# A change to a kernel

A Trainium2 kernel in raw Bass. Each change is traced through the code before it is run; then its result is given, and at the end why.

## The inputs

From the reference program:

~~~python
D_MODEL = 1024
BATCH = 1
SEQ = 256
DEPTH = 1
LRU_WIDTH = 1024
LRU_BLOCKS = 16
LRU_BLOCK_W = LRU_WIDTH // LRU_BLOCKS
CONV_WIDTH = 4
LRU_C = 8.0
HEAD_DIM = 64
N_Q_HEADS = 16
N_KV_HEADS = 4
Q_PER_KV = N_Q_HEADS // N_KV_HEADS
ATTN_WIDTH = N_Q_HEADS * HEAD_DIM
KV_WIDTH = N_KV_HEADS * HEAD_DIM
WINDOW = 128
BLOCK = 128
ROPE_THETA = 10000.0
D_FF = 2816
MACARON_SCALE = 0.5
NORM_EPS = 1e-6
MASK_VALUE = -1e30
IN_WIDTH = 2 * LRU_WIDTH + ATTN_WIDTH + 2 * KV_WIDTH + 2 * D_MODEL
IN_SPLITS = (
    LRU_WIDTH,
    2 * LRU_WIDTH,
    2 * LRU_WIDTH + ATTN_WIDTH,
    2 * LRU_WIDTH + ATTN_WIDTH + KV_WIDTH,
    2 * LRU_WIDTH + ATTN_WIDTH + 2 * KV_WIDTH,
    2 * LRU_WIDTH + ATTN_WIDTH + 2 * KV_WIDTH + D_MODEL,
)
DEPTH_2 = 2
CONV_WIDTH_2 = 512
CONV_GROUPS = 8
CONV_K = 3
MLA_HEADS = 8
MLA_Q_LORA = 256
MLA_KV_LORA = 128
MLA_NOPE = 64
MLA_ROPE = 32
MLA_V = 64
MLA_QK = MLA_NOPE + MLA_ROPE
DIL_PATTERNS = ((128, 1), (512, 4), (2048, 16))
DIL_HEADS = 8
def setup_inputs(seed=0):
    out = dict(first_inputs(seed))
    for name, value in second_inputs(seed + 1).items():
        if name != "x":
            out[name + "_2"] = value
    return out
def setup_inputs(seed=0):
    import zlib
    import numpy as np
    out = dict(_drawn_inputs(seed))
    spreads = {}
    factors = {'lru_b_a': 8.0,
     'lru_b_x': 8.0,
     'attn_sinks': 2.697,
     'ffn2_post_g': 3.133,
     'norm_g_2': 4.304,
     'b_gate_2': 4.319,
     'conv_b_2': 25.754,
     'q_a_norm_g_2': 8.0,
     'kv_a_norm_g_2': 8.0,
     'mla_q_norm_g_2': 8.0,
     'mla_k_norm_g_2': 8.0,
     'dil_q_norm_g_2': 30.447,
     'dil_k_norm_g_2': 30.14}
    for name, (base, spread) in spreads.items():
        noise = np.random.default_rng([zlib.crc32(name.encode()), seed]).standard_normal(out[name].shape)
        drawn = base * np.exp(spread * noise) if base else spread * noise
        out[name] = jnp.asarray(drawn.astype(out[name].dtype))
    for name, factor in factors.items():
        out[name] = (out[name] * factor).astype(out[name].dtype)
    return out
~~~

## The kernel

This version passes the check below. Parts that the changes do not touch are left out, as marked.

~~~python
import math
from contextlib import ExitStack
import concourse.bass as bass
import numpy as np
from concourse import mybir
F32 = mybir.dt.float32
F32R = mybir.dt.float32r
ALU = mybir.AluOpType
ACT = mybir.ActivationFunctionType
AX = mybir.AxisListType
P = 128
SEQ = 256
# ... lines 13 to 19 left out
TILE = 1024
RAW = 4
# ... lines 22 to 68 left out
        at, after = layer_at(layer), layer_at(layer + 1)
# ... lines 70 to 78 left out
        at, s = min(free)
# ... lines 80 to 105 left out
        self.eng, self.sem, self.n = eng, sem, 0
# ... lines 107 to 135 left out
def block_program(nc, x, x_feat, weights, consts, params1, gains, lru_w, layer_params, gate_bias, out):
    ctx = ExitStack()
    with ctx:
        def sb(name, shape, dt=F32, align=32):
            return ctx.enter_context(nc.sbuf_tensor(name, shape, dt, align_bytes=align))
        def sem(name):
            return ctx.enter_context(nc.semaphore(name))
        raw = sb("raw", [P, RAW, TILE])
# ... lines 144 to 187 left out
        gain_row = view(1024, D)
        lru_blocks = view(0, 2, KD, P)
        par = view(2048, N_B1)
        half_bias = view(2152, 2 * KD)
        c4 = view(2168, KD)
        soft = view(2176, 6, KD)
        sink_exp = view(2224, TOK * Q_HEADS)
        kv_tok = view(2304, TOK, 512)
        q_t = view(3328, KD, SEQ)
        k_t = view(5376, KV_HEADS // 2, SEQ)
        gate_t = view(5888, 2, TOK, D)
        xb = view(9984, KD, XB_W)
        xc = view(12064, KD, SEQ)
        lru_a = view(14112, KD, SEQ)
        lru_i = view(16160, KD, SEQ)
        lru_e = view(18208, KD, SEQ)
        q_tok = view(14112, TOK, D)
        lru_tl = view(9984, KD, SEQ)
        gelu = norm[:, :, :].rearrange("p t (f s) -> p (t f) s", s=SEQ)
        merged1 = view(18208, TOK, D)
        merge_tmp1 = view(14112, TOK, 512)
        ff_t = view(9984, TOK, FF_STEP)
        ff_a = view(9984 + 512, TOK, FF_STEP)
        lp = view(0, N_LP)
        dil_v = view(256, DIL_GROUPS, TOK, 512)
        dil_q = view(3328, 4 * DIL_GROUPS, SEQ)
        dil_k = view(6400, 4 * DIL_GROUPS, SEQ)
        mla_v = view(9472, TOK, 512)
        y_feat = view(10496, 4, SEQ)
        ga_t = view(11520, 3, TOK, D)
        qk = view(11520, TOK, 2 * MLA_HEADS, QK)
        qk_sq = view(14592, TOK, 2 * MLA_HEADS, QK)
        mla_t = view(17664, 2 * MLA_HEADS, SEQ)
        conv_in = view(17664 + 1024, 4, SEQ + CONV2 - 1)
        a_c = view(17664, 4, SEQ)
        a_y = view(17664 + 2056, 4, SEQ)
        a_z = view(17664, 4, SEQ)
        merged2 = view(17664, TOK, D)
        merge_tmp2 = view(17664 + 2048, TOK, 512)
        ff_b = view(11008, TOK, FF_STEP)
        pre_rows = [None, view(3328, D), view(2304, D), view(5888, D), view(9472, D)]
        def slot(t):
            s = SLOT_OF[t]
            if s < BASE_SLOTS:
                return w_hi[:, s, :], w_lo[:, s, :]
            if s >= BASE_SLOTS + 4:
                return tail_hi[:, s - BASE_SLOTS - 4, :], tail_lo[:, s - BASE_SLOTS - 4, :]
            hi, lo, f = ((y2_hi, y2_lo, 4), (y2_hi, y2_lo, 0), (y1_hi, y1_lo, 4), (y1_hi, y1_lo, 0))[s - BASE_SLOTS]
            return [v[:, f:f + 4, :].rearrange("p f s -> p (f s)") for v in (hi, lo)]
        psum = ctx.enter_context(nc.psum_tensor("psum", [P, 8, 512], F32))
        def gate_bank(i, tok):
            return (0, 1, 3)[(2 * i + tok) % 3]
        def gate_tile(base, i):
            return base + 6 * i - 2 if i else base
        def first_feat(k):
            at = (k % 4) * SEQ
            return norm[:, k // 4, at:at + SEQ]
        def first_pair(q):
            at = (q % 2) * 2 * SEQ
            return norm[:, q // 2, at:at + 2 * SEQ]
        def sums_of(u):
            qt, heads = UNITS1[u]
            lo = qt * Q_HEADS + min(heads)
            return lo, lo + len(heads)
        def norm_count(n, tok, b):
            return 4 * n + 2 * tok + b + 1 if n else b + 1
        def hidden_count(f, i, toks):
            return (FF_STEPS + 1) * f + i + 1 + (toks[0] if len(toks) == 1 else 0)
        def pair(fill):
            return psum[:, 2 * (fill % 2):2 * (fill % 2) + 2, :]
        def strided(v):
            return v.rearrange("p (a r) -> p r a", r=STRIDE)
        def grouped(v):
            return v.rearrange("p (r a) -> p r a", r=STRIDE)
        def second_half(fill):
            return pair(fill).rearrange("p b n -> p (b n)")
        def wide(b, n):
            return psum[:, b:8, :].rearrange("p b n -> p (b n)")[:, 0:n]
        HEAD_BANKS = [(6, 0, 0), (7, 4, 0), (6, 0, 1), (7, 4, 1)]
        def head_bank(e):
# ... lines 268 to 274 stand in the diff
        hi_ready = sem("hi_ready")
        lo_ready = sem("lo_ready")
        weights_used = sem("weights_used")
        x_loaded = [sem(f"x_loaded{i}") for i in range(TOK)]
        feat_loaded = [sem(f"feat_loaded{i}") for i in range(KD // 2)]
        first_gain_loaded = sem("first_gain_loaded")
        ident_loaded = sem("ident_loaded")
        params_loaded = sem("params_loaded")
        small_loaded = sem("small_loaded")
        gain_loaded = sem("gain_loaded")
        layer_loaded = sem("layer_loaded")
        bias_loaded = sem("bias_loaded")
        x_ready = sem("x_ready")
        x_stored = sem("x_stored")
        power_set = sem("power_set")
        mean_ready = sem("mean_ready")
        act_step = sem("act_step")
        dve_step = sem("dve_step")
        squares_ready = sem("squares_ready")
        rstd_ready = sem("rstd_ready")
        idle_operand = sem("idle_operand")
        first_rows_done = sem("first_rows_done")
        norm_turned = sem("norm_turned")
        norm_hi = sem("norm_hi")
        norm_lo = sem("norm_lo")
        post_squares = sem("post_squares")
        post_rstd = sem("post_rstd")
        swish_tanh = sem("swish_tanh")
        scale_ready = sem("scale_ready")
        hidden_ready = sem("hidden_ready")
        hidden_turned = sem("hidden_turned")
        hidden_hi = sem("hidden_hi")
        hidden_lo = sem("hidden_lo")
        act_freed = sem("act_freed")
        dve_freed = sem("dve_freed")
        scores_ready = sem("scores_ready")
        max_ready = sem("max_ready")
        exp_done = sem("exp_done")
        probs_normed = sem("probs_normed")
        sums_inverted = sem("sums_inverted")
        probs_scaled = sem("probs_scaled")
        probs_turned = sem("probs_turned")
        probs_act = sem("probs_act")
        probs_dve = sem("probs_dve")
        values_ready = sem("values_ready")
        values_read = sem("values_read")
        fold_ready = sem("fold_ready")
        abs_exp = sem("abs_exp")
        rope_ready = sem("rope_ready")
        qk_turned = sem("qk_turned")
        q_copied = sem("q_copied")
        k_copied = sem("k_copied")
        edge_cleared = sem("edge_cleared")
        conv_begun = sem("conv_begun")
        conv_done = sem("conv_done")
        lru_loaded = sem("lru_loaded")
        gate_squashed = sem("gate_squashed")
        q_copied_b = sem("q_copied_b")
        sink_done = sem("sink_done")
        half_swish = sem("half_swish")
        ri_ready = sem("ri_ready")
        tl_ready = sem("tl_ready")
        decay_ready = sem("decay_ready")
        decay_squared = sem("decay_squared")
        gelu_squared = sem("gelu_squared")
        gelu_arg = sem("gelu_arg")
        gelu_tanh = sem("gelu_tanh")
        gelu_ready = sem("gelu_ready")
        sqrt_arg = sem("sqrt_arg")
        sqrt_done = sem("sqrt_done")
        lru_lo = sem("lru_lo")
        heads_hi = sem("heads_hi")
        heads_lo = sem("heads_lo")
        merged_ready = sem("merged_ready")
        merged_turned = sem("merged_turned")
        merged_hi = sem("merged_hi")
        merged_lo = sem("merged_lo")
        lora_squares = sem("lora_squares")
        lora_rstd = sem("lora_rstd")
        lora_ready = sem("lora_ready")
        lora_turned = sem("lora_turned")
        lora_hi = sem("lora_hi")
        lora_lo = sem("lora_lo")
        dil_squares = sem("dil_squares")
        dil_sums = sem("dil_sums")
        dil_rstd = sem("dil_rstd")
        dil_normed = sem("dil_normed")
        dil_turned = sem("dil_turned")
        dil_copied = sem("dil_copied")
        up_copied = sem("up_copied")
        mla_squares = sem("mla_squares")
        mla_sums = sem("mla_sums")
        mla_rstd = sem("mla_rstd")
        mla_ready = sem("mla_ready")
        mla_turned = sem("mla_turned")
        mla_copied = sem("mla_copied")
        silu_tanh = sem("silu_tanh")
        ya_ready = sem("ya_ready")
        ya_hi = sem("ya_hi")
        ya_lo = sem("ya_lo")
        FILLS1 = "AAAAA" + "AA" + "AA" + "A" + "AA" + "AAA" + "VVVV"
        (F_KV, F_Q0, F_Q1, F_XB0, F_XB1, F_GATE0, F_GATE1, F_R0, F_I0, F_GL0, F_R1, F_I1, F_GL1, F_GA0,
         F_GA1, F_PL0, F_PL1, F_PA0, F_PA1) = range(19)
        FILLS2 = "AAA" + "AA" + "AAAAAAA" + "VV" + "AVVV" + "VVVVVV" + "VVVVVV"
        FREED = {"A": act_freed, "V": dve_freed}
        def freed(fill, layer=None):
            fills = FILLS1 if layer is None else FILLS2
            who = fills[fill]
            n = fills[:fill + 1].count(who)
            if layer is None:
                return FREED[who], n
            return FREED[who], At(FILLS1.count(who) + n, layer, FILLS2.count(who))
        def fill_of(chunk):
            return chunk if chunk < 3 else chunk + 2
        def chunk_at(base, chunk):
            return base + (4 * chunk if chunk < 3 else 4 * chunk + 3)
        block = ctx.enter_context(nc.Block())
        @block.sync
        def _(sp):
# ... lines 394 to 402 stand in the diff
            done = TOK * (2 + LAYERS)
            sp.wait_ge(x_ready, done + 1)
            sp.dma_start(out[0:P, :], res[:, 0, :]).then_inc(x_stored, 16)
            for h in range(2):
                part = slice(512 * h, 512 * (h + 1))
                sp.wait_ge(x_ready, done + 2 + h)
                sp.dma_start(out[P:2 * P, part], res[:, 1, part]).then_inc(x_stored, 16)
            sp.wait_ge(x_stored, 16 * 3)
        @block.gpsimd
        def _(pool):
            pool.memset(power[:, :], -0.5).then_inc(power_set, 1)
            pool.wait_ge(power_set, 1)
            jobs = 0
            def inverse_root(at, n, width, done, factor=1.0):
                nonlocal jobs
                jobs = jobs + 1
                pool.tensor_scalar(mean[:, 0:n], squares[:, at:at + n],
                                   1.0 / (width * factor ** 2), EPS / factor ** 2,
                                   ALU.mult, ALU.add).then_inc(mean_ready, 1)
                pool.wait_ge(mean_ready, jobs)
                pool.tensor_tensor(rstd[:, at:at + n], mean[:, 0:n], power[:, 0:n], ALU.pow).then_inc(done, 1)
            def pre_root(n, tok):
                pool.wait_ge(squares_ready, TOK * n + tok + 1)
                inverse_root(tok, 1, D, rstd_ready)
                pool.wait_ge(rstd_ready, TOK * n + tok + 1)
            def post_root(n, tok):
                pool.wait_ge(post_squares, TOK * n + tok + 1)
                inverse_root(2 + tok, 1, D, post_rstd, (0.5, 1.0, 0.5)[n])
                pool.wait_ge(post_rstd, TOK * n + tok + 1)
            for tok in range(TOK):
                pre_root(0, tok)
            for n in range(3):
                for tok in range(TOK):
                    post_root(n, tok)
                    pre_root(n + 1, tok)
            for l in range(LAYERS):
                if l:
                    for tok in range(TOK):
                        pre_root(3 + l, tok)
                def dil(j):
                    pool.wait_ge(dil_sums, At(j + 1, l, 6))
                    inverse_root(8 + 16 * (j % 2), 16, HEAD, dil_rstd)
                    pool.wait_ge(dil_rstd, At(j + 1, l, 6))
                pool.wait_ge(lora_squares, At(1, l, 1))
                inverse_root(4, 2, 256, lora_rstd)
                pool.wait_ge(lora_rstd, At(1, l, 2))
                inverse_root(6, 2, 128, lora_rstd)
                pool.wait_ge(lora_rstd, At(2, l, 2))
                for j in range(6):
                    dil(j)
                    if j in (2, 3):
                        pool.wait_ge(mla_sums, At(j - 1, l, 2))
                        inverse_root(40 + 16 * (j - 2), 16, QK, mla_rstd)
                        pool.wait_ge(mla_rstd, At(j - 1, l, 2))
        @block.scalar
        def _(act):
            step = Steps(act, act_step)
            next_tile = 0
# ... lines 461 to 467 stand in the diff
                for _ in range(most):
                    if next_tile < ALL_TILES and FREE_AT[next_tile] <= done:
                        split_hi(next_tile)
                        next_tile += 1
            def pre_square(n, tok):
                if n == 0:
                    act.wait_ge(x_loaded[tok], 16)
                else:
                    act.wait_ge(x_ready, TOK * (n - 1) + tok + 1)
                junk = (probs, probs_t)[tok if n == 0 else 0][:, :] if n in (0, 2) else norm[:, tok, :]
                act.activation(junk, res[:, tok, :], ACT.Square,
                               accum_out=squares[:, tok:tok + 1]).then_inc(squares_ready, 1)
            def post_square(n, tok, last):
                if tok == 0:
                    act.wait_ge(first_rows_done, n + 1)
                else:
                    act.wait_ge(weights_used, last)
                act.activation(norm[:, tok, :], wide(4 + 2 * tok, D), ACT.Square,
                               accum_out=squares[:, 2 + tok:3 + tok]).then_inc(post_squares, 1)
            def x_copy(n, tok):
                for b in range(2):
                    act.wait_ge(norm_turned, 4 * (n - 1) + 2 * tok + b + 1)
                    act.activation(x_hi[:, 4 * b:4 * b + 4, tok * P:(tok + 1) * P],
                                   psum[:, 4 + 2 * tok + b, :].rearrange("p (k s) -> p k s", s=P), ACT.Copy
                                   ).then_inc(norm_hi, 1)
            def first_copy(q):
                act.wait_ge(feat_loaded[q], 16)
                for k in (2 * q, 2 * q + 1):
                    ins = act.activation(x_hi[:, k, :], first_feat(k), ACT.Copy, scale=first_gain[:, k:k + 1])
                ins.then_inc(norm_hi, 1)
            def load_pre(n):
                act.dma_start(pre_rows[n], gains[2 + n, :, :]).then_inc(pre_loaded[n], 16)
            def bank_copies(dst, f0, src, scale, done):
                for b in range(2):
                    act.activation(dst[:, f0 + 2 * b:f0 + 2 * b + 2, :].rearrange("p f s -> p (f s)"),
                                   src[:, 512 * b:512 * (b + 1)], ACT.Copy, scale=scale).then_inc(done, 1)
            def load_gain(n):
                act.dma_start(gain_row, gains[n, :, :]).then_inc(gain_loaded, 16)
            def load_layer(l):
                act.dma_start(lp, layer_params[l, :, :]).then_inc(layer_loaded, 16)
            def swish(f, i, tok, base):
                if tok == 0:
                    act.wait_ge(gate_done, FF_STEPS * f + i + 1)
                else:
                    act.wait_ge(weights_used, gate_tile(base, i) + 4)
                n = 2 * (FF_STEPS * f + i) + tok
                if i:
                    act.wait_ge(half_swish, n - 1)
                else:
                    act.wait_ge(scale_ready, 2 * (TOK * f + tok) + 1)
                act.activation(ff_t[:, tok, :], psum[:, gate_bank(i, tok), 0:FF_STEP], ACT.Tanh,
                               scale=ff_scale[:, tok:tok + 1]).then_inc(swish_tanh, 1)
            def hidden_copy(f, i, toks):
                act.wait_ge(hidden_turned, hidden_count(f, i, toks))
                cols = slice(toks[0] * P, (toks[-1] + 1) * P)
                h = 2 * (i % 2)
                act.activation(y1_hi[:, h:h + 2, cols], psum[:, 2, :].rearrange("p (a s) -> p a s", s=SEQ)[:, :, cols],
                               ACT.Copy).then_inc(hidden_hi, 1)
            def block1_scales():
                act.wait_ge(params_loaded, 16)
                act.wait_ge(small_loaded, 16)
                step.link(act.activation(soft[:, 0, :], par[:, B_LAM:B_LAM + KD], ACT.Abs))
                act.activation(soft[:, 1, :], soft[:, 0, :], ACT.Exp, scale=-1.0).then_inc(abs_exp, 1)
            def ffn(f, base):
                if f == 1:
                    swish(1, 0, 0, base)
                    refill(base, 2)
                    x_copy(2, 1)
                    load_gain(2)
                    load_layer(0)
                    load_pre(3)
                refill(base + 1)
                if f == 0:
                    swish(0, 0, 0, base)
                refill(base + 2)
                swish(f, 0, 1, base)
                refill(base + 4)
                swish_first = f == 1
                if swish_first:
                    swish(f, 1, 0, base)
# ... lines 548 to 783 left out
            for l in range(LAYERS):
# ... lines 785 to 811 left out
                def dil_copy(j):
# ... lines 813 to 820 left out
                    elif g:
# ... lines 822 to 962 left out
        def _(dve):
            step = Steps(dve, dve_step)
            next_tile = 0
            def split_lo(t):
                hi, lo = slot(t)
                dve.wait_ge(hi_ready, t + 1)
                dve.tensor_tensor(lo, raw[:, t % RAW, :], hi.bitcast(F32), ALU.subtract).then_inc(lo_ready, 1)
# ... lines 970 to 1611 left out
        def _(pe):
# ... lines 1613 to 1620 left out
            def rows_product(t, tok, xs, ks, width, out_of, first, last, rows=None):
# ... lines 1622 to 1628 left out
                if tok == 0:
                    pe.wait_ge(lo_ready, t + 1)
# ... lines 1631 to 1647 left out
            def dense_features(t, q, out_):
# ... lines 1649 to 1655 left out
                pe.wait_ge(lo_ready, t + 1)
# ... lines 1657 to 1868 left out
            for c in range(2, MIX_CHUNKS - 1):
# ... lines 1870 to 1886 left out
                for q in range(4):
# ... lines 1888 to 1896 left out
                    elif 3 <= c <= 6:
                        dense_features(t + q, q, pair(chunk_fill[c]))
                    elif c < 15:
# ... lines 1900 to 1902 left out
                    elif c == 15 and q == 0:
# ... lines 1904 to 1933 left out
            for l in range(LAYERS):
# ... lines 1935 to 1944 left out
                def dil_items(qt, heads, g):
# ... lines 1946 to 1948 left out
                    for res in range(STRIDE if g else 1):
                        for n in [m + half * b for m in range(half) for b in range(2)]:
# ... lines 1951 to 1961 left out
                            elif g == 1:
# ... lines 1963 to 2029 left out
                for c in range(2, LAYER_CHUNKS):
# ... lines 2031 to 2034 left out
                    for q in range(4):
                        if 10 <= c <= 15:
                            dense_features(t + q, q, pair(fill))
                        elif 8 <= c <= 9:
# ... lines 2039 to 2149 left out
    for at in (xbr, gate, g_lru, g_attn):
# ... lines 2151 to 2168 left out
        for at in [dq + 1024] + [dk + 512 * g for g in range(3)] + [dv + 512 * g for g in range(3)] + [
                b_z, c_z, a_c, a_x, a_b, a_z] + [gates + 512 * g for g in range(GATE_CHUNKS)]:
# ... lines 2171 to 2189 left out
    at = C_DIL
# ... lines 2191 to 2200 left out
    for at, half in ((C_ROPE1, HALF), (C_ROPE2, ROPE2 // 2)):
# ... lines 2202 to 2208 left out
def kernel(**inputs):
# ... lines 2210 to 2238 left out
    arrays = {
        "x": named["x"].reshape(SEQ, D),
        "x_feat": named["x"].reshape(SEQ, KD // 2, 2, P).transpose(1, 3, 2, 0).reshape(KD // 2, P, 2 * SEQ), "weights": weight_tiles(named), "consts": constants(named["ffn1_pre_g"][0]),
# ... lines 2242 to 2251 left out
~~~

## The check

Each version is built for the chip and then run in the instruction-level simulator with its race detector on. The run must end, and the outputs must be finite and agree with the reference within bounds. A version can fail by a data race, a semaphore race, a deadlock, NaN or inf, wrong values, a read of memory that it has not written, or a refusal by the build. The simulator fills memory that was never written with NaN and refuses most reads of bytes that still belong to an earlier tile.

## Change 1, to the kernel above

~~~diff
--- before.py
+++ after.py
@@ -268,7 +268,8 @@
             bank, f0, tok = HEAD_BANKS[e]
             return (psum[:, bank, :].rearrange("p (f q) -> p f q", q=P),
                     (slice(None), slice(f0, f0 + 4), slice(tok * P, (tok + 1) * P)))
-        raw_loaded = [sem(f"raw_loaded{i}") for i in range(RAW)]
+        raw_loaded = [sem(f"raw_loaded{i}") for i in range(RAW // 2)]
+        first_loaded = [sem(f"first_loaded{i}") for i in range(RAW)]
         pre_loaded = [sem(f"pre_loaded{i}") for i in range(5)]
         gate_done = sem("gate_done")
         pre_scaled = sem("pre_scaled")
@@ -394,9 +395,13 @@
             for t in range(ALL_TILES):
                 if t < KD // 2:
                     sp.dma_start(first_pair(t), x_feat[t, :, :]).then_inc(feat_loaded[t], 16)
-                if t >= RAW:
-                    sp.wait_ge(lo_ready, t - RAW + 1)
-                sp.dma_start(raw[:, t % RAW, :], weights[t, :, :]).then_inc(raw_loaded[t % RAW], 16)
+                at = t % RAW
+                if t < RAW:
+                    sp.dma_start(raw[:, at, :], weights[t, :, :]).then_inc(first_loaded[t], 16)
+                elif t % 2 == 0:
+                    sp.wait_ge(lo_ready, t - RAW + 2)
+                    sp.dma_start(raw[:, at:at + 2, :], weights[t:t + 2, :, :].rearrange("t p n -> p t n")
+                                 ).then_inc(raw_loaded[at // 2], 16)
                 if t == 3:
                     for tok in range(TOK):
                         sp.dma_start(res[:, tok, :], x[tok * P:(tok + 1) * P, :]).then_inc(x_loaded[tok], 16)
@@ -461,7 +466,10 @@
             def split_hi(t):
                 if FREE_AT[t]:
                     act.wait_ge(weights_used, FREE_AT[t])
-                act.wait_ge(raw_loaded[t % RAW], 16 * (t // RAW + 1))
+                if t < RAW:
+                    act.wait_ge(first_loaded[t], 16)
+                else:
+                    act.wait_ge(raw_loaded[t % RAW // 2], 16 * (t // RAW))
                 act.activation(slot(t)[0], raw[:, t % RAW, :], ACT.Copy).then_inc(hi_ready, 1)
             def refill(done, most=2):
                 nonlocal next_tile
~~~

### Trace

1. The hunks in order.
   - Hunk 1: `raw_loaded` shrinks from 4 to 2 semaphores, and a new list `first_loaded` of 4 appears.
   - Hunk 2 (SP queue): tiles 0 to 3 load singly and signal `first_loaded[t]`. From tile 4 on, even `t` loads tiles `t` and `t+1` in one DMA into `raw[:, at:at+2, :]`, after `lo_ready >= t-RAW+2`, and signals `raw_loaded[at // 2]`. Odd `t` issues no weight load.
   - Hunk 3 (ScalarE): `split_hi` waits on `first_loaded[t]` for `t < 4`, otherwise on `raw_loaded[t % RAW // 2]` at `16 * (t // RAW)`.

2. Semaphore budget. The change nets two more semaphores. The printed list holds well under 150 names, lists included. The Trainium skill gives 256 per NeuronCore. There is room.

3. Index and count of the wait. Python evaluates `t % RAW // 2` as `(t % 4) // 2`.
   - t=4: index 0, value 16. t=5: index 0, value 16.
   - t=6 and t=7: index 1, value 16.
   - t=8 and t=9: index 0, value 32. t=100 and t=101: index 0, value 400.
   On the issuing side, t=4 adds 16 to index 0, t=6 adds 16 to index 1 and t=8 brings index 0 to 32. For t=100 the pairs on index 0 are 4, 8, ..., 100, which is 25 loads, or 400. First, middle and late values agree.

4. Are tiles 0 to 3 counted twice or missed? They increment only `first_loaded[0..3]`, each once by 16, and `split_hi` waits for 16 on the same index. `raw_loaded` starts at zero at tile 4, which explains the dropped `+ 1`. Nothing is missed.

5. Does the pair overwrite a slot still being read? Pair t=4 writes slots 0 and 1, which hold tiles 0 and 1. The wait is `lo_ready >= 2`. `split_lo` increments `lo_ready` once per tile, on the VectorE instruction that reads `raw[:, t % RAW, :]`, so 2 means tiles 0 and 1 have been subtracted. ScalarE's read of the same bytes precedes, because `split_lo` opens with `dve.wait_ge(hi_ready, t + 1)`. For t=6 the wait is 4: tiles 2 and 3. For t=8 it is 6: tiles 4 and 5. In general the count `t-2` covers tiles up to `t-3`, exactly the later slot's old owner. Both readers are closed.

6. Can a wait on `raw_loaded[0]` be met by two loads in flight? The Trainium skill warns that two DMAs in flight on one semaphore can make an intermediate count pass early. Pair t=8 is issued only after `lo_ready >= 6`. That needs `lo(5)`, hence `hi_ready >= 6`, hence ScalarE's wait for 16 on index 0 has passed for tiles 4 and 5. The pair at t=4 has posted its whole 16 before the next load on index 0 begins. Pairs 4 and 6 may overlap, but they use different semaphores. The suspicion ends at that chain.

7. Does VectorE need its own load wait? `split_lo` reads `raw` after `hi_ready >= t+1`, and that increment sits on the ScalarE instruction that waited for the load. It never named `raw_loaded`, so the printed lines have no old name with index 2 or 3 left behind.

8. Is the DMA operand legal and of matching shape? The destination is [128, 2, 1024], with partition in dim 0, and `at` is 0 or 2, so `at:at+2` stays inside 4 slots. The source `weights[t:t+2]` is [2, 128, 1024], rearranged to [128, 2, 1024]; its last dim stays contiguous. Tile `t` lands in slot `at` and tile `t+1` in slot `at+1`, matching `(t+1) % RAW` for even `t`. The partition step stays in dim 0 on the SBUF side, as the Trainium skill requires. Descriptor counts are small: 256 runs of 4 KiB across 16 engines.

9. Is the last pair whole? An odd `ALL_TILES` would leave only one tile for `weights[t:t+2]` against a destination of two. Its definition is left out. The visible pieces point to an even total. An FFN advances six tiles a step (`base + 6 * i - 2`), and 2816/256 = 11 steps give 66. Mixing chunks hold four tiles. `chunk_at` adds 3 extra tiles per layer, an odd number, but `DEPTH_2 = 2` layers make 6. No printed line gives an odd tile.

10. Can the later wait close a cycle? Tile t=4 formerly needed `lo(0)` and now needs `lo(1)`. In general an even tile `t` needs `lo(t-3)` rather than `lo(t-4)`, while an odd tile `t` still needs `lo(t-4)`. The look-ahead that ScalarE has over VectorE thus falls from four tiles to three at even tiles. On the data side, `lo(t-3)` needs `hi(t-3)`, which needs its own load and `weights_used >= FREE_AT[t-3]`, a count of tiles already consumed. None of these names tile `t`.

11. Program order is the remaining part of that question. ScalarE's `refill(done, most=2)` splits at most two tiles by default. A cycle would need VectorE to place `lo(t-3)` behind a wait on ScalarE work issued after `hi(t)`. If VectorE's refills follow the same pattern, with two tiles a visit, `lo(t-3)` belongs to an earlier visit than the one pairing with `hi(t)`. VectorE's refill calls are left out, so the exact slack cannot be counted. The printed lines show no such cycle.

12. Does the changed loop disturb the other loads? `first_pair(t)` still goes out for t of 0 to 3, and the `if t == 3` branch is outside the new `if/elif`, so both `x_loaded` loads are issued before the first blocking wait at t=4. The x tiles cannot be held up by it.

13. Weighing. The counts, slots, overwrite guard and semaphore sharing all close. The riskiest new access is the write of slot `at+1` by the pair DMA, closed by `sp.wait_ge(lo_ready, t - RAW + 2)`. What remains is the reduced slack between ScalarE and VectorE, a possible deadlock that rests on unseen lines, and the parity of `ALL_TILES`, which the visible arithmetic makes even. The forecast is that the version passes.

Verdict before the run: it passes the check (chance of passing: 77 in 100).

### Result

The version passed the check. It also gave the right result on a Trainium2 chip.

## Why change 1 passed

A near version failed with a semaphore race:

~~~text
SemaphoreRace: Activation (I-682) waits for semaphore $100 raw_loaded0 >= 16, which can be met by SP (I-55) (incremented it to 16) and also by SP (I-57) (incremented it to 32): on hardware the wait may pass after either.
~~~

From that version to this one:

~~~diff
--- before.py
+++ after.py
@@ -270,4 +270,5 @@
                     (slice(None), slice(f0, f0 + 4), slice(tok * P, (tok + 1) * P)))
         raw_loaded = [sem(f"raw_loaded{i}") for i in range(RAW // 2)]
+        first_loaded = [sem(f"first_loaded{i}") for i in range(RAW)]
         pre_loaded = [sem(f"pre_loaded{i}") for i in range(5)]
         gate_done = sem("gate_done")
@@ -397,5 +398,5 @@
                 at = t % RAW
                 if t < RAW:
-                    sp.dma_start(raw[:, at, :], weights[t, :, :]).then_inc(raw_loaded[at // 2], 16)
+                    sp.dma_start(raw[:, at, :], weights[t, :, :]).then_inc(first_loaded[t], 16)
                 elif t % 2 == 0:
                     sp.wait_ge(lo_ready, t - RAW + 2)
@@ -466,5 +467,8 @@
                 if FREE_AT[t]:
                     act.wait_ge(weights_used, FREE_AT[t])
-                act.wait_ge(raw_loaded[t % RAW // 2], 16 * (t // RAW + 2) if t >= RAW else 16 * (t % 2 + 1))
+                if t < RAW:
+                    act.wait_ge(first_loaded[t], 16)
+                else:
+                    act.wait_ge(raw_loaded[t % RAW // 2], 16 * (t // RAW))
                 act.activation(slot(t)[0], raw[:, t % RAW, :], ACT.Copy).then_inc(hi_ready, 1)
             def refill(done, most=2):
~~~

The easiest place to break is the count of the first four loads. SP issues tiles 0 to 3 with no wait between them, so two of them that share a semaphore can be in flight together. The near version did that: `.then_inc(raw_loaded[at // 2], 16)` put tiles 0 and 1 on `raw_loaded0`, and `split_hi(0)` waited for 16. The message names this: the wait `raw_loaded0 >= 16` can be met by SP (I-55) and by SP (I-57). The counts in the message, 16 and 32, make these the first two loads on `raw_loaded0`, which are tiles 0 and 1. The skill's DMA page gives the hardware rule: a DMA's 16 increments come from engines that finish independently, so a later load's early increments can fill an earlier load's count.

Here `first_loaded[t]` has a single DMA, and `act.wait_ge(first_loaded[t], 16)` can be met only by all of it.

The pairs still reuse `raw_loaded[at // 2]`, but never two in flight. Pair 8 follows `sp.wait_ge(lo_ready, t - RAW + 2)`, here 6. `split_lo(5)` waits for `hi_ready` 6, so ScalarE has already passed 16 on index 0. The same wait guards both slots: `t - 2` subtractions cover tile `t - 3`, the old owner of slot `at + 1`.

The trace in hindsight. Steps 4 and 6 decided it: a semaphore per first tile, and a chain that keeps two pairs off one count. Step 4 checked that each count is met once, without asking what sharing would do; step 6 cited the rule that answers this. Recounted: t=100 waits for 16 * 25 = 400 after 25 loads on index 0; pair 8 waits for `lo_ready` 6; an even tile now needs tile `t - 3`. Steps 9 and 11 rested on left-out lines, the total of `ALL_TILES` and VectorE's refill calls. The pass settles that the build accepts the pair DMA and that the reduced look-ahead does not deadlock in the simulator; the reported chip run gave the right result as well.

To carry over. When loads are merged or their semaphores shared, check for each semaphore, unless its wait takes the total of the DMAs in flight on it, that the next DMA on it is ordered after the wait for the previous one's full count, or after the increments which that wait counts, and check the opening loads, which have no such wait, separately.
